# A change to a kernel

A Trainium2 kernel in raw Bass. Each change is traced through the code before it is run; then its result is given, and at the end why.

## The inputs

From the reference program:

~~~python
D_MODEL = 1024
BATCH = 1
SEQ = 512
DEPTH = 1
DEC_BATCH = 8
DEC_SEQ = 8
PAST_LEN = 4096
PAGE_SIZE = 128
BRANCH_W = 512
CHUNK = 128
GM_GROUPS = 8
GM_HD = BRANCH_W // GM_GROUPS
RW_HEADS = 8
RW_HD = BRANCH_W // RW_HEADS
RW_W_LORA = 64
RW_A_LORA = 64
RW_G_LORA = 128
RW_COLS = 3 * BRANCH_W + RW_W_LORA + RW_A_LORA + RW_G_LORA
XA_HEADS = 4
XA_HD = BRANCH_W // XA_HEADS
N_MEM = 256
N_BRANCH = 3
IN_COLS = 2 * BRANCH_W + RW_COLS + BRANCH_W + N_BRANCH * D_MODEL
IN_SPLITS = (BRANCH_W, 2 * BRANCH_W, 2 * BRANCH_W + RW_COLS, 3 * BRANCH_W + RW_COLS)
RW_SPLITS = (BRANCH_W, 2 * BRANCH_W, 3 * BRANCH_W, 3 * BRANCH_W + RW_W_LORA,
             3 * BRANCH_W + RW_W_LORA + RW_A_LORA)
N_GROUPS = 4
EXP_PER_GROUP = 8
EXP_TOPK = 2
EXP_FF = 512
RMS_EPS = 1e-6
LN_EPS = 1e-5
GN_EPS = 64e-5
kernel_name = "hybrid_gmlp_rwkv7_memxattn_hiermoe_step"
~~~

The reference program's inputs, by name, type and shape:

~~~text
x_prompt: float32 [1, 512, 1024]
x_sample: float32 [8, 8, 1024]
state_rwkv_S: float32 [1, 8, 8, 64, 64]
state_rwkv_shift: float32 [1, 8, 1792]
cache_mem_k: float32 [1, 8, 256, 4, 128]
cache_mem_v: float32 [1, 8, 256, 4, 128]
mem_prompt: float32 [1, 256, 1024]
norm1_g: float32 [1, 1024]
w_in: float32 [1, 1024, 6400]
gate_b: float32 [1, 3072]
gm_ln_g: float32 [1, 512]
gm_ln_b: float32 [1, 512]
gm_ws: float32 [1, 8, 128, 128]
gm_bs: float32 [1, 8, 128]
rw_mu: float32 [1, 1792]
rw_w0: float32 [1, 512]
rw_w2: float32 [1, 64, 512]
rw_a0: float32 [1, 512]
rw_a2: float32 [1, 64, 512]
rw_g2: float32 [1, 128, 512]
rw_k_k: float32 [1, 512]
rw_k_a: float32 [1, 512]
rw_r_k: float32 [1, 8, 64]
rw_lnx_g: float32 [1, 512]
rw_lnx_b: float32 [1, 512]
xa_wk: float32 [1, 1024, 512]
xa_wv: float32 [1, 1024, 512]
w_branch: float32 [1, 3, 512, 1024]
w_out: float32 [1, 1024, 1024]
norm2_g: float32 [1, 1024]
rg_w: float32 [1, 1024, 4]
rg_b: float32 [1, 4]
re_w: float32 [1, 4, 1024, 8]
re_b: float32 [1, 4, 8]
e_wg: float32 [1, 4, 8, 1024, 512]
e_wu: float32 [1, 4, 8, 1024, 512]
e_wd: float32 [1, 4, 8, 512, 1024]
final_g: float32 [1024]
~~~

## The kernel

This version passes the check below. Parts that the changes do not touch are left out, as marked.

~~~python
from contextlib import ExitStack
import concourse.bass as bass
import concourse.mybir as mybir
import numpy as np
from concourse.alu_op_type import AluOpType as ALU
ACT = mybir.ActivationFunctionType
AX = mybir.AxisListType
F32 = mybir.dt.float32
F32R = mybir.dt.float32r
I32 = mybir.dt.int32
U32 = mybir.dt.uint32
D = 1024
KD = D // 128
SEQ = 512
DB, DS = 8, 8
NS = DB * DS
NT = SEQ + NS
W = 512
NB = W // 128
# ... lines 20 to 24 left out
HD = 64
CH = 128
GG = 8
NM = 256
XH = 4
NG, NE = 4, 8
EX = NG * NE
# ... lines 32 to 46 left out
    def __init__(self, sem, names, ahead=0):
        self.sem, self.names, self.at, self.ahead = sem, list(names), {}, ahead
# ... lines 49 to 52 left out
    def done(self, instruction, name):
        assert self.names[self.next % len(self.names)] == name, (self.names[self.next % len(self.names)], name)
        self.next += 1
        instruction.then_inc(self.sem, 1)
    def wait(self, engine, name, i=0):
        value = i * len(self.names) + (self.ahead * len(self.names) + self.at[name])
        if isinstance(i, int):
            engine.wait_ge(self.sem, value)
        else:
            await_round(engine, self.sem, value)
# ... lines 63 to 66 left out
        self.engine, self.sem, self.base, self.n = engine, sem, 0, 0
# ... lines 68 to 80 left out
    def add(kind, src, width, parts, tiles=KD):
# ... lines 82 to 99 left out
def build(nc, x_prompt, x_sample, state_rwkv_S, state_rwkv_shift, cache_mem_k, cache_mem_v, mem_prompt,
# ... lines 101 to 106 left out
    with ctx:
# ... lines 108 to 113 left out
        def sb(name, shape, dtype=F32, at=None):
            n = 4
            for s in shape[1:]:
                n *= s
            return nc.alloc_sbuf_tensor_at(name, shape, dtype, offset=place(n) if at is None else at)
        def sem(name):
            return ctx.enter_context(nc.semaphore(name))
        banks8 = ctx.enter_context(nc.psum_tensor("bank", [128, 8, 512], F32))
        psum = [banks8[:, b, :] for b in range(8)]
# ... lines 123 to 133 left out
        ident = sb("ident", [128, 128])
        i64 = sb("i64", [128, 64])
        ones = sb("ones", [128, 128])
        before = sb("before", [128, 128])
# ... lines 138 to 160 left out
        o_xa = sb("o_xa", [128, NB, NT], F32, z + 18432)
        z3 = z + 27648
# ... lines 163 to 165 left out
        rows = sb("rows", [P_OK, 128], F32, z3 + 28672)
# ... lines 167 to 176 left out
        w2 = sb("w2a2", [128, W], F32, zs + 27904)
        g2 = sb("g2", [128, W], F32, zs + 29952)
# ... lines 179 to 212 left out
        ug = sb("ug", [128, 5, W], F32, z3)
        vg = sb("vg", [128, 5, W], F32, z3 + 10240)
        wn = sb("wn", [128, GG, CH], F32, z3 + 20480)
        wt = sb("wt", [128, GG, CH], F32, z3 + 24576)
        wsn = sb("wsn", [NS, GG, NS], F32, z3 + 28672)
        wst = sb("wst", [NS, GG, NS], F32, z3 + 30720)
        lng = sb("lng", [128, 2, W], F32, z3 + 32768)
# ... lines 220 to 231 stand in the diff
        prob = sb("prob", [128, XH, NM], F32, z3 + 47104)
        prt = sb("prt", [128, XH * 2, 128], F32, z3 + 51200)
        smx = sb("smx", [128, 4, XH], F32, z3 + 55296)
        assert z3 + 55360 <= 229368
# ... lines 236 to 321 left out
        kinds = [u[0] for u in units]
        first_unit = {k: kinds.index(k) for k in kinds}
        x_loaded = [sem(f"xrows{t}_loaded") for t in range(5)]
# ... lines 325 to 331 stand in the diff
        consts_ready = sem("consts_ready")
        Steps.constant = consts_ready
        hi_ready, lo_ready, unit_used = sem("hi_ready"), sem("lo_ready"), sem("unit_used")
# ... lines 335 to 356 left out
        dve_r = Steps(sem("dve_r"), ["prev"] + [("mixed", b) for b in MIX[0:6]] + [("sum", b) for b in range(NB)] + ["floor", "norm"]
                      + [("kkn", 0), ("b0", 0), ("kkn", 1), ("b0", 1), ("mixed", 0), ("kkn", 2), ("b0", 2), ("mixed", 1)]
                      + [("kkn", 3), ("b0", 3), ("mixed", 2), ("mixed", 3)] + [(w, b) for w in ("kf", "rk") for b in range(NB)]
                      + [("done", b) for b in range(NB)] + ["ends", "last"] + [("mixed", b) for b in range(8, 12)])
        pool_r = Steps(sem("pool_r"), [("last", b) for b in MIX])
# ... lines 362 to 383 left out
        dve_st = Steps(sem("dve_st"), ["bw"] + [("spread", b) for b in range(NB)] + [("s", 0)]
                       + [("scale", b) for b in range(NB)] + [("s", c) for c in range(1, NC)])
        pe_gn = Steps(sem("pe_gn"), [("mean", 0), ("bonus", 0), ("var", 0), ("scale", 0), ("g", 0), ("bonus", 1), ("g", 1),
                                     ("mean", 1, 0), ("mean", 1, 1), ("var", 1), ("scale", 1, 0), ("scale", 1, 1)])
# ... lines 388 to 394 left out
        act_g = Steps(sem("act_g"), ["w0", "w1", "ws", "root"] + [("o", t) for t in range(5)])
        dve_g = Steps(sem("dve_g"), ["var"] + [("vn", t) for t in range(5)] + [("o", t) for t in range(5)])
        pool_g = Steps(sem("pool_g"), ["zero", "causal"])
# ... lines 398 to 406 stand in the diff
        act_m = Steps(sem("act_m"), [("oh", n) for n in range(3)] + [("mh", d) for d in range(KD)])
        dve_m = Steps(sem("dve_m"), [("ol", n) for n in range(3)] + [("ml", d) for d in range(KD)])
        w_in_v = w_in[0].rearrange("(k p) n -> p k n", p=128)
# ... lines 410 to 426 left out
        dve_t = Steps(sem("dve_t"), ["sumsq", "ms", "rstd", "lg", "dg", "sel", "places", "rows", "lists", "addr", "de", "c12", "tab"])
        pool_t = Steps(sem("pool_t"), ["far", "rows", "xg"])
# ... lines 429 to 439 left out
        def moe_sp(sp):
# ... lines 441 to 447 left out
            sp.dma_start(fgb[:, :], final_g.rearrange("(a d) -> a d", a=1).to_broadcast([128, D])).then_inc(fg_loaded, 16)
# ... lines 449 to 474 left out
            for t in range(4):
                dve_f.wait(sp, ("y", t))
                sp.dma_start(y_prompt[0, 128 * t:128 * t + 128, :], h[:, t, :]).then_inc(stored, 16)
            dve_f.wait(sp, ("y", 4))
            sp.dma_start(y_sample.rearrange("b t d -> (b t) d"), h[0:NS, 4, :]).then_inc(stored, 16)
            sp.wait_ge(stored, 16 * (6 + NB + 5))
# ... lines 481 to 519 left out
        def out_act(act, c):
# ... lines 521 to 529 left out
            for t, (_, tn) in enumerate(TILES):
# ... lines 531 to 538 left out
                act_o.done(act.activation(sqj[0:tn, :], h[0:tn, t, 256 * c:256 * c + 256], ACT.Square,
                                          accum_out=ssqp[0:tn, c, t:t + 1]), ("sq", c, t))
# ... lines 541 to 581 left out
        def moe_pe(pe):
# ... lines 583 to 591 left out
            dve_t.wait(pe, "rows")
# ... lines 593 to 674 left out
        def moe_dve(dve, seq):
            pool_t.wait(dve, "rows")
# ... lines 677 to 696 left out
            def top(src, n):
                for t in range(5):
                    last = dve.max(mx[n][:, t, :], src[:, t, :])
                seq(last)
                for t in range(5):
                    last = dve.max_index(mi[n][:, t, :], mx[n][:, t, :], src[:, t, :])
# ... lines 703 to 714 left out
            for k in range(2):
                last = dve.scalar_tensor_tensor(eid[:, k, :], ix[:, 0, :], float(NE), ix[:, 1 + k, :], ALU.mult, ALU.add)
            seq(last)
            for k in range(2):
                last = dve.tensor_tensor(oh12[:, k, :, :], iota5(EX), wide(eid[:, k, :], EX), ALU.is_equal)
# ... lines 720 to 791 left out
        def moe_pool(pool, seq):
# ... lines 793 to 798 left out
            for n in range(2):
                for k in range(2):
                    last = pool.iota(row_i[:, n, k, :], [[256 * (n + 1), 5]], base=2 + 2 * n * k, channel_multiplier=2 * (n + 1))
# ... lines 802 to 840 left out
        def general_sp(sp):
            pe_m.wait(sp, ("d", EX - 1))
            with sp.If(some_overflow(sp)):
                with sp.Fori(0, EX) as e:
                    for n in range(3):
                        src = (wgu[n] if n < 2 else wdn)[bass.ds(e, 1)].rearrange("a p k f -> (a p) k f")
                        sp.dma_start(slots[n][:, :].rearrange("p (k n) -> p k n", k=4 if n < 2 else 2), src).then_inc(more_loaded, 16)
# ... lines 848 to 906 left out
        def _(sp):
            def load_unit(u):
# ... lines 909 to 922 left out
                src = {"in": w_in[0], "wk": xa_wk[0], "wv": xa_wv[0], "out": w_out[0]}[what]
# ... lines 924 to 929 left out
            def store(out, in_):
                sp.dma_start(out, in_).then_inc(stored, 16)
            for t in range(4):
                sp.dma_start(x_sb[:, t, :], x_prompt[0, 128 * t:128 * t + 128, :]).then_inc(x_loaded[t], 16)
                if t == 0:
                    sp.dma_start(g1b[:, :], norm1_g.to_broadcast([128, D])).then_inc(g1_loaded, 16)
# ... lines 936 to 941 left out
            for at, src in ((P_MU, rw_mu), (P_W0, rw_w0), (P_A0, rw_a0), (P_KK, rw_k_k), (P_KA, rw_k_a),
                            (P_RK, rw_r_k.rearrange("a h n -> a (h n)")), (P_GB, gate_b), (P_LG, rw_lnx_g), (P_LB, rw_lnx_b),
                            (P_G2, norm2_g)):
                v = src.rearrange("a (c p) -> (a c) p", p=128)
                sp.dma_start(rows[at:at + v.shape[0], :], v).then_inc(par_loaded, 16)
            sp.dma_start(okr[:, :], gm_bs[0]).then_inc(par_loaded, 16)
            load_units(1, 2, 3)
            for b in range(DB):
                sp.dma_start(bs_s[DS * b:DS * b + DS, :], gm_bs[0, :, 0:DS].rearrange("g t -> t g"),
# ... lines 951 to 962 left out
            sp.wait_ge(stored, 16 * (2 + NB))
# ... lines 964 to 967 left out
            sp.wait_ge(stored, 16 * (3 + NB))
            sp.dma_start(wn[:, :, :], gm_ws[0].rearrange("g t s -> t g s")).then_inc(gm_loaded, 16)
            sp.dma_start(lng[:, 0, :], gm_ln_g.to_broadcast([128, W])).then_inc(gm_loaded, 16)
            sp.dma_start(lng[:, 1, :], gm_ln_b.to_broadcast([128, W])).then_inc(gm_loaded, 16)
            pool_g.wait(sp, "zero")
            for b in range(DB):
                sp.dma_start(wsn[DS * b:DS * b + DS, :, DS * b:DS * b + DS],
                             gm_ws[0, :, 0:DS, 0:DS].rearrange("g t s -> t g s")).then_inc(diag_loaded, 16)
# ... lines 976 to 979 left out
            sp.wait_ge(stored, 16 * (4 + NB))
# ... lines 981 to 989 left out
            sp.dma_start(g2b[:, :], norm2_g.to_broadcast([128, D])).then_inc(g2_loaded, 16)
# ... lines 991 to 994 left out
            sp.dma_start(rb[:, 0:NG], rg_b.to_broadcast([128, NG])).then_inc(wr_loaded, 16)
            sp.dma_start(rb[:, NG:NG + EX], re_b.rearrange("a g e -> a (g e)").to_broadcast([128, EX])).then_inc(wr_loaded, 16)
            for n in range(2 * DB):
# ... lines 998 to 1009 stand in the diff
            sp.dma_start(tab_d.rearrange("(p n) a -> p (n a)", p=128), far[:, :]).then_inc(far_stored, 16)
            sp.wait_ge(unit_used, first_unit["out"])
            for t in range(4):
# ... lines 1013 to 1016 left out
        def _(pe):
            def unit(u):
# ... lines 1019 to 1025 left out
                if kind in ("rwkv", "q", "merge"):
                    def rows(tile0, wcols, nk, xh_, xl_, m):
# ... lines 1028 to 1037 left out
                    if kind == "merge":
                        b = (n // 2) % 3
                        rows(0, 0, KD, xn_(xnh), xn_(xnl), 0)
                        mm = rows(KD, 0, NB, lambda k, c: oh[:, NB * b + k, c], lambda k, c: ol[:, NB * b + k, c], 1)
                    else:
                        for m in range(2):
                            mm = rows(0, 128 * m, KD, xn_(xnh), xn_(xnl), m)
# ... lines 1045 to 1172 left out
            def scores(it):
                pair_ = PAIRS[it]
                if it == 0:
                    dve_r.wait(pe, "last")
# ... lines 1177 to 1196 left out
            def level(c, n):
                a, t, last = place_of[c][1], sx[set_of[c]], levels_of[c] - 1
# ... lines 1199 to 1266 left out
            def each_sample(bank, x, terms):
                for b in range(NB):
# ... lines 1269 to 1272 left out
                    for t in range(DB):
                        for p in (0, 64):
                            mm = pe.matmul(psum[bank][p:p + 64, 64 * b + DS * t:64 * b + DS * t + DS], s0t[p:p + 64, b, t, :],
                                           ra[p:p + 64, b, SMP, x, DS * t:DS * t + DS], start=False, stop=(t == DB - 1),
                                           skip_group_check=True)
# ... lines 1278 to 1290 left out
            def sample_s(b, bank):
                n = set_of[SMP]
                dve_st.wait(pe, ("scale", b))
                for lhs, rhs in ((us_t[:, b, :], bsp), (vb[n][:, 0, b, :], ksp)):
                    for p in (0, 64):
                        pe.matmul(psum[bank][p:p + 64, :], lhs[p:p + 64, :], rhs[p:p + 64, b, :, :], start=(rhs is bsp), stop=False,
                                  skip_group_check=True)
# ... lines 1298 to 1464 left out
            for g in range(GG):
                mm = pe.transpose(psum[2][0:NS, NS * g:NS * g + NS], wsn[:, g, :], ident[0:NS, 0:NS])
# ... lines 1467 to 1476 left out
            for t, (t0, tn) in enumerate(TILES):
# ... lines 1478 to 1480 left out
                for b in range(NB):
                    mm = pe.transpose(psum[t % 3][:, 128 * b:128 * b + tn], ug[0:tn, t, 128 * b:128 * b + 128],
                                      ident[0:tn, 0:tn])
# ... lines 1484 to 1489 left out
            for n, (m, g) in enumerate(MG):
                bank = psum[6 + n % 2]
                if n >= 2:
                    dve_x.wait(pe, ("lo", *MG[n - 2]))
                for k in range(4):
                    mm = pe.transpose(bank[:, 128 * k:128 * k + 128], mn[:, m, 512 * g + 128 * k:512 * g + 128 * k + 128],
                                      ident[:, :])
                pe_x.done(mm, ("mem", m, g))
            dve_x.wait(pe, ("lo", 1, 1))
# ... lines 1499 to 1502 left out
            for m in range(2):
                for x in range(XH):
                    mm = pe.transpose(psum[6 + m][:, 128 * x:128 * x + 128], kn[:, m, 128 * x:128 * x + 128], ident[:, :])
                pe_x.done(mm, f"kt{m}")
            act_x.wait(pe, "kt1")
            def score(t, t0, tn):
                for x in range(XH):
                    mm = pe.matmul(psum[x // 2][0:tn, NM * (x % 2):NM * (x % 2) + NM], qt[:, x, t0:t0 + tn], ktm[:, x, :],
                                   start=True, stop=True)
                pe_x.done(mm, ("score", t))
            for t in range(4):
                if t >= 1:
                    act_x.wait(pe, ("p", t - 1))
                    dve_x.wait(pe, ("max", t - 1))
                score(t, 128 * t, 128)
                idle_products(pe, 5, 18)
                dve_x.wait(pe, ("p", t))
                for n in range(8):
                    mm = pe.transpose(psum[2 + n // 4][:, 128 * (n % 4):128 * (n % 4) + 128],
                                      prob[:, n // 2, 128 * (n % 2):128 * (n % 2) + 128], ident[:, :])
                pe_x.done(mm, ("turned", t))
                act_x.wait(pe, ("turned", t))
                dve_x.wait(pe, ("turned", t))
                for x in range(XH):
                    for m in range(2):
                        mm = pe.matmul(psum[4][:, 128 * x:128 * x + 128], vn[:, m, 128 * x:128 * x + 128],
                                       prt[:, 2 * x + m, :], start=(m == 0), stop=(m == 1))
                pe_x.done(mm, ("o", t))
# ... lines 1531 to 1565 stand in the diff
            units_of("merge")
            dve_m.wait(pe, ("ml", KD - 2))
            units_of("out")
            moe_pe(pe)
# ... lines 1570 to 1582 left out
        def unit_low(u):
            _, _, _, c0, c1, tiles = units[u]
            return low[:, u % 4, 0:tiles * (c1 - c0)].rearrange("p (k n) -> p k n", n=c1 - c0)
        def loads_of(u):
# ... lines 1587 to 1592 stand in the diff
        def _(act):
            seq = Sequence(act, act_seq)
            upto = split_plan()
            def split(u):
# ... lines 1597 to 1599 left out
                act.activation(unit_high(u), unit_raw(u), ACT.Copy).then_inc(hi_ready, 1)
            dve_n1.wait(act, "clear")
            act_n1.done(act.activation(rstd[:, 6:7], rstd[:, 7:8], ACT.Sqrt), "table")
            def root(t):
                tn = TILES[t][1]
                act.wait_ge(x_loaded[t], 16)
                act_n1.done(act.activation(xq[0:tn, :], x_sb[0:tn, t, :], ACT.Square, accum_out=ssq[0:tn, t:t + 1]), ("sq", t))
                act_n1.wait(act, ("sq", t))
                act_n1.done(act.activation(rstd[:, t:t + 1], ssq[:, t:t + 1], ACT.Sqrt, bias=rstd[:, 7:8], scale=1.0 / D), ("root", t))
            def high(t):
                t0, tn = TILES[t]
                for g in range(2):
                    pe_n1.wait(act, ("turned", t, g))
                    act_n1.done(act.activation(xnh[:, 4 * g:4 * g + 4, t0:t0 + tn],
                                               psum[(2 * t + g) % 7][:, :].rearrange("p (k n) -> p k n", n=128)[:, :, 0:tn],
                                               ACT.Copy), ("hi", t, g))
# ... lines 1616 to 1625 left out
            act_n1.done(act.activation(par[:, 0:P_OK], psum[7][:, 0:P_OK], ACT.Copy), "par")
            act_n1.done(act.activation(bs_t[:, :], psum[7][:, 128:128 + GG], ACT.Copy), "bs")
            dve_n1.wait(act, "ok")
            def keep(b):
# ... lines 1630 to 1635 left out
                act.activation(mix[n % 2][:, 0:SEQ], pt[:, b, 1:SEQ + 1], ACT.Copy, scale=keep_)
                act_r.done(act.activation(mix[n % 2][:, SEQ:NT].rearrange("p (s t) -> p s t", t=DS), samples(b)[:, :, 1:DS + 1],
                                          ACT.Copy, scale=keep_), ("t", b))
            def decay_or_rate(n):
# ... lines 1640 to 1642 left out
                act.activation(dst[b][:, 0:SEQ], psum[6][:, :], ACT.Sigmoid, bias=par[:, c + b:c + b + 1])
                act_r.done(act.activation(dst[b][:, SEQ:NT], psum[7][:, 0:NS], ACT.Sigmoid, bias=par[:, c + b:c + b + 1]), (w, b))
            def square(b):
                dve_r.wait(act, ("mixed", NB + b))
                act_r.done(act.activation(sq[b][:, :], pt[:, NB + b, 0:NT], ACT.Square, scale=par[:, P_KK + b:P_KK + b + 1]), ("sq", b))
            for u in range(RWKV_UNITS):
                upto(min(u + 3, RWKV_UNITS), split)
                act.wait_ge(unit_used, u + 1)
                act.activation(two(pt[:, ROW0[u], 1:SEQ + 1]), rwkv_pair(u, 0)[:, :, 0:256], ACT.Copy)
                act_evac.done(act.activation(samples(ROW0[u])[:, :, 1:DS + 1],
                                             rwkv_pair(u, 0)[:, 1, 256:320].rearrange("p (s t) -> p s t", t=DS), ACT.Copy), u)
# ... lines 1654 to 1682 left out
                elif u == 4:
                    for b in range(NB):
                        dve_r.wait(act, ("b0", b))
                        act_r.done(act.activation(aa[b][:, :], aa[b][:, :], ACT.Identity, bias=par[:, P_OK + b:P_OK + b + 1],
                                                  scale=par[:, P_KA + b:P_KA + b + 1]), ("m", b))
# ... lines 1688 to 1692 left out
            def power(c, n):
# ... lines 1694 to 1697 left out
                if n < levels_of[c] - 2:
                    last = act.activation(t[:, 1:3, :, :], halves(2 * a), ACT.Copy)
                else:
                    last = act.activation(t[:, 2, :, :], halves(2 * a)[:, 1], ACT.Copy)
# ... lines 1702 to 1713 left out
            def turned_kt(it):
                pe_turn.wait(act, ("kt", it))
                for a, c in enumerate(PAIRS[it]):
                    last = act.activation(kt[set_of[c]][:, :, :], halves(5)[:, a], ACT.Copy)
                act_turn.done(last, ("kt", it))
            for it in range(ROUNDS):
# ... lines 1720 to 1722 left out
                for n in range(6):
# ... lines 1724 to 1769 left out
                    if it == 4:
# ... lines 1771 to 1776 left out
                        elif n == 4:
                            dve_gn.wait(act, ("unit", 0))
                            for b in range(NB):
                                last = act.activation(o_rw[:, b, 0:256], o_rw[:, b, 0:256], ACT.Identity,
                                                      bias=par[:, P_LB + b:P_LB + b + 1], scale=par[:, P_LG + b:P_LG + b + 1])
                            act_gn.done(last, ("affine", 0))
            pe_st.wait(act, "sfin")
            act_st.done(act.activation(sfin[:, :, :], heads3(psum[6][:, 0:256]), ACT.Copy), "sfin")
# ... lines 1785 to 1789 left out
            for n in range(2):
                dve_gn.wait(act, ("unit", 1, n))
                for b in (2 * n, 2 * n + 1):
                    last = act.activation(o_rw[:, b, 256:NT], o_rw[:, b, 256:NT], ACT.Identity,
                                          bias=par[:, P_LB + b:P_LB + b + 1], scale=par[:, P_LG + b:P_LG + b + 1])
                act_gn.done(last, ("affine", 1, n))
            for u in range(first_unit["u"], first_unit["v"] + 2):
                upto(u + 3, split)
                act.wait_ge(unit_used, u + 1)
                if u == first_unit["u"]:
                    act.wait_ge(stored, 16 * (3 + NB))
# ... lines 1801 to 1807 left out
            for n in range(2):
                pe_g.wait(act, f"w{n}")
                act_g.done(act.activation(wt[:, 4 * n:4 * n + 4, :], psum[n][:, :].rearrange("p (g n) -> p g n", n=128),
                                          ACT.Copy), f"w{n}")
            pe_g.wait(act, "ws")
            act_g.done(act.activation(wst[:, :, :], psum[2][0:NS, :].rearrange("p (g n) -> p g n", n=NS), ACT.Copy), "ws")
            dve_g.wait(act, "var")
            act_g.done(act.activation(mv[:, :, 1], mv[:, :, 1], ACT.Sqrt), "root")
            for t, (t0, tn) in enumerate(TILES):
                pe_g.wait(act, ("turned", t))
                act_g.done(act.activation(o_gm[:, :, t0:t0 + tn],
                                          psum[t % 3][:, :].rearrange("p (b n) -> p b n", n=128)[:, :, 0:tn], ACT.Copy), ("o", t))
            for u in range(first_unit["q"], first_unit["q"] + 2):
# ... lines 1821 to 1823 left out
                act.activation(two(qt[:, 2 * n, 0:SEQ]), prompt_of(u, 0), ACT.Copy)
                act_evac.done(act.activation(qt[:, 2 * n, SEQ:NT], sample_of(u, 0), ACT.Copy), u)
            for n, (m, g) in enumerate(MG):
                pe_x.wait(act, ("mem", m, g))
                act_x.done(act.activation(mth[:, 4 * g:4 * g + 4, 128 * m:128 * m + 128],
                                          psum[6 + n % 2][:, :].rearrange("p (k n) -> p k n", n=128), ACT.Copy), ("hi", m, g))
            for u in range(first_unit["wk"], first_unit["wv"] + 2):
                upto(min(u + 3, len(units)), split)
                if kinds[u] == "wk":
                    act.wait_ge(unit_used, u + 1)
                    act_evac.done(act.activation(kn[:, :, units[u][3]:units[u][4]],
                                                 psum[4 * (u % 2)][:, :].rearrange("p (m n) -> p m n", n=256), ACT.Copy), u)
            for m in range(2):
# ... lines 1837 to 1850 stand in the diff
                pe_x.wait(act, ("o", t))
                act_x.done(act.activation(o_xa[:, :, 128 * t:128 * t + 128],
                                          psum[4][:, :].rearrange("p (x t) -> p x t", t=128), ACT.Copy), ("o", t))
            for b in range(DB):
# ... lines 1855 to 1865 stand in the diff
                act_m.done(act.activation(oh[:, NB * n:NB * n + NB, :], o[:, :, :], ACT.Copy), ("oh", n))
            for u in range(first_unit["merge"], first_unit["out"]):
                upto(min(u + 3, len(units)), split)
# ... lines 1869 to 1871 left out
                bias = par[:, P_GB + KD * b + d:P_GB + KD * b + d + 1]
                if n >= 2:
                    dve_evac.wait(act, u - 2)
                act.activation(two(gate[n % 2][:, 0:SEQ]), prompt_of(u, 0), ACT.Sigmoid, bias=bias)
                act_evac.done(act.activation(gate[n % 2][:, SEQ:NT], sample_of(u, 0), ACT.Sigmoid, bias=bias), u)
                if b == 2:
                    dve_evac.wait(act, u)
                    act_m.done(act.activation(mh[:, d, :], mt[:, d, :], ACT.Copy), ("mh", d))
# ... lines 1880 to 1884 left out
        def _(dve):
# ... lines 1886 to 1894 left out
            def normed(t):
                tn = TILES[t][1]
                act_n1.wait(dve, ("root", t))
                seq(dve.reciprocal(rstd[:, t:t + 1], rstd[:, t:t + 1]))
# ... lines 1899 to 1922 left out
            for b in range(RB):
                last = dve.tensor_copy(samples(b)[:, :, 0], psum[6][:, DB * b:DB * b + DB])
            dve_r.done(last, "prev")
            def row9(ap):
                return ap.rearrange("p (c n) -> p c n", n=C)
            def mixed(b):
                t, mu = mix[MIX.index(b) % 2], par[:, P_MU + b:P_MU + b + 1]
                act_r.wait(dve, ("t", b))
                pool_r.wait(dve, ("last", b))
# ... lines 1932 to 1965 left out
                    dve_r.done(dve.tensor_tensor(bb[:, b, :], bb[:, b, :], sig[b][:, :], ALU.mult), ("done", b))
# ... lines 1967 to 2067 left out
            for it in range(ROUNDS):
# ... lines 2069 to 2075 left out
                for n in range(6):
# ... lines 2077 to 2096 left out
                    if it == 4:
# ... lines 2098 to 2110 left out
                        elif n == 4:
                            pe_gn.wait(dve, ("scale", 0))
# ... lines 2113 to 2130 left out
            dve_gn.done(dve.reciprocal(gnr[1][:, :, :], gnr[1][:, :, :]), ("inverse", 1))
            for n in range(2):
                pe_gn.wait(dve, ("scale", 1, n))
# ... lines 2134 to 2152 left out
            seq(dve.reciprocal(mv[:, :, 1], mv[:, :, 1]))
# ... lines 2154 to 2158 left out
            for t, (_, tn) in enumerate(TILES):
# ... lines 2160 to 2162 left out
                bias = (bs_s if t == 4 else bs_t)[0:tn, :].unsqueeze(2).to_broadcast([tn, GG, HD])
                seq(dve.tensor_tensor(heads3(gtmp[0:tn, :]), heads3(psum[3 + t][0:tn, :]), bias, ALU.add))
                dve_g.done(dve.tensor_tensor(ug[0:tn, t, :], ug[0:tn, t, :], gtmp[0:tn, :], ALU.mult), ("o", t))
            for u in range(first_unit["q"], first_unit["q"] + 2):
                upto(u + 3, split)
                dve.wait_ge(unit_used, u + 1)
                if u == first_unit["q"]:
                    act_g.wait(dve, ("o", 4))
                    dve.wait_ge(stored, 16 * (4 + NB))
                n = units[u][1]
                dve.tensor_copy(two(qt[:, 2 * n + 1, 0:SEQ]), prompt_of(u, 1))
                dve_evac.done(dve.tensor_copy(qt[:, 2 * n + 1, SEQ:NT], sample_of(u, 1)), u)
            for n, (m, g) in enumerate(MG):
                act_x.wait(dve, ("hi", m, g))
                cut = (slice(None), slice(4 * g, 4 * g + 4), slice(128 * m, 128 * m + 128))
                dve_x.done(dve.tensor_tensor(mtl[cut], psum[6 + n % 2][:, :].rearrange("p (k n) -> p k n", n=128),
                                             mth[cut].bitcast(F32), ALU.subtract), ("lo", m, g))
            for u in range(first_unit["wk"], first_unit["wv"] + 2):
                upto(min(u + 3, len(units)), split)
                if kinds[u] == "wv":
# ... lines 2183 to 2203 stand in the diff
            for x in range(XH):
                last = dve.tensor_copy(qm[:, x, :].rearrange("p (b n) -> p b n", n=NS + DS)[:, :, 0:DS],
                                       qt[:, x, SEQ:NT].rearrange("p (b n) -> p b n", n=DS))
            dve_x.done(last, "qm")
            for b in range(DB):
# ... lines 2209 to 2218 stand in the diff
                                             ALU.subtract), ("ol", n))
            for u in range(first_unit["merge"], first_unit["out"]):
                upto(min(u + 3, len(units)), split)
                act_evac.wait(dve, u)
# ... lines 2223 to 2229 left out
                dve.tensor_tensor(two(dst[:, 0:SEQ]), two(gate[n % 2][:, 0:SEQ]), prompt_of(u, 1), ALU.mult)
                last = dve.tensor_tensor(dst[:, SEQ:NT], gate[n % 2][:, SEQ:NT], sample_of(u, 1), ALU.mult)
                if b > 0:
                    seq(last)
                    last = dve.tensor_tensor(mt[:, d, :], mt[:, d, :], prod[:, :], ALU.add)
                dve_evac.done(last, u)
# ... lines 2236 to 2245 left out
            dve_o.done(dve.tensor_tensor(wr[:, :, :], wr[:, :, :], par[:, P_G2:P_G2 + KD].unsqueeze(2).to_broadcast([128, KD, NG + EX]),
# ... lines 2247 to 2255 left out
        def _(pool):
# ... lines 2257 to 2260 left out
            seq(pool.memset(ident[:, :], 0.0))
            select(ident[:, :], [[-1, 128]], 0, 1, ALU.not_equal, 1.0)
# ... lines 2263 to 2273 left out
            for p in (0, 64):
                select(own[p:p + 64, :], [[-DS, DB]], 0, 1, ALU.is_ge, 0.0)
                select(own[p:p + 64, :], [[DS, DB]], DS - 1, -1, ALU.is_ge, 0.0)
            for m, sign, op in ((low_s, 1, ALU.is_gt), (up[:, :, 1, :], -1, ALU.is_gt), (up[:, :, 0, :], -1, ALU.is_ge)):
# ... lines 2278 to 2280 left out
                seq(pool.tensor_tensor(m[:, 1, :].rearrange("p (b s) -> p b s", s=DS), m[:, 0, :].rearrange("p (b s) -> p b s", s=DS),
                                       own[:, :].unsqueeze(2).to_broadcast([128, DB, DS]), ALU.mult))
            seq(pool.memset(restart[:, :], 1.0))
            seq(pool.memset(restart[:, 0:SEQ:C], 0.0))
            pool.memset(restart[:, SEQ:NT:DS], 0.0).then_inc(consts_ready, 1)
            pe_r.wait(pool, "shift_in")
            pool.memset(e1[:, :, 0:NC * (C + 1):C + 1], 1.0).then_inc(ones_ready, 1)
            pool.memset(e1[:, :, NC * (C + 1):E1W:DS + 1], 1.0).then_inc(ones_ready, 1)
            for b in MIX:
                u, m = unit_of_row[b]
                (dve_evac if m else act_evac).wait(pool, u)
                pool_r.done(pool.tensor_copy(ends_p[:, b, :], pt[:, b, SEQ:585:9]), ("last", b))
            dve_gn.wait(pool, ("o", 1, 1))
            pool.wait_ge(stored, 16 * (3 + NB))
            pool_g.done(pool.memset(wsn[:, :, :], 0.0), "zero")
            pool.wait_ge(gm_loaded, 16 * (3 + DB))
            seq(pool.affine_select(out=wn[:, :, :], in_=wn[:, :, :], compare_op=ALU.is_ge, fill=0.0, base=0,
                                   pattern=[[0, GG], [-1, CH]], channel_multiplier=1))
# ... lines 2299 to 2304 stand in the diff
        "rw_a2", "rw_g2", "rw_k_k", "rw_k_a", "rw_r_k", "rw_lnx_g", "rw_lnx_b", "xa_wk", "xa_wv", "w_branch",
        "w_out", "norm2_g", "rg_w", "rg_b", "re_w", "re_b", "e_wg", "e_wu", "e_wd", "final_g"]
_OUTS = [(1, SEQ, D), (DB, DS, D), (1, 1, 2 * NB, HD, HD), (1, 1, RW), (1, 1, NM, XH, 128), (1, 1, NM, XH, 128),
         (1, DB, 2 * NB, HD, HD), (1, DB, RW), (1, DB, DS, W)]
# ... lines 2309 to 2324 left out
~~~

## The check

Each version is built for the chip and then run in the instruction-level simulator with its race detector on. The run must end, and the outputs must be finite and agree with the reference within bounds. A version can fail by a data race, a semaphore race, a deadlock, NaN or inf, wrong values, a read of memory that it has not written, or a refusal by the build. The simulator fills memory that was never written with NaN and refuses most reads of bytes that still belong to an earlier tile.

## Change 1, to the kernel above

~~~diff
--- before.py
+++ after.py
@@ -220,12 +220,14 @@
         bst = sb("bst", [128, 5, 6], F32, z3 + 36864)
         mv = sb("mv", [128, 5, 2], F32, z3 + 36992)
         gtmp = sb("gtmp", [128, W], F32, z3 + 37056)
+        KVS = 6
         qt = sb("qt", [128, XH, NT], F32, z3)
         mn = sb("mn", [128, 2, D], F32, z3 + 9216)
         qm = sb("qm", [128, XH, NT], F32, z3 + 9216)
         mth = sb("mth", [128, KD, NM], F32R, z3 + 18432)
         mtl = sb("mtl", [128, KD, NM], F32R, z3 + 26624)
-        kvs = sb("kvs", [128, 4, 2, W], F32, z3 + 18432)
+        kvs = sb("kvs", [128, KVS, 2, W], F32, z3 + 18432)
+        prm = sb("prm", [128, 2 * XH, NT], F32, z3)
         kn = sb("kn", [128, 2, W], F32, z3 + 34816)
         vn = sb("vn", [128, 2, W], F32, z3 + 38912)
         ktm = sb("ktm", [128, XH, NM], F32, z3 + 43008)
@@ -325,7 +327,8 @@
         g1_loaded, par_loaded = sem("g1_loaded"), sem("par_loaded")
         rw_loaded, gm_loaded, diag_loaded, mem_loaded = sem("rw_loaded"), sem("gm_loaded"), sem("diag_loaded"), sem("mem_loaded")
         s0_loaded, x2_loaded = sem("s0_loaded"), sem("x2_loaded")
-        kv_loaded = [sem(f"kv_loaded{n}") for n in range(4)]
+        kv_loaded = [sem(f"kv_loaded{n}") for n in range(KVS)]
+        prm_clear = sem("prm_clear")
         slot_loaded = [sem(f"slot{n}_loaded") for n in range(4)]
         stored = sem("stored")
         pool_seq, act_seq, dve_seq = sem("pool_seq"), sem("act_seq"), sem("dve_seq")
@@ -398,9 +401,9 @@
         MG = [(m, g) for m in range(2) for g in range(2)]
         pe_x = Steps(sem("pe_x"), [("mem", *x) for x in MG] + ["kt0", "kt1"]
                      + [(w, t) for t in range(4) for w in ("score", "turned", "o")]
-                     + [("skt", b) for b in range(DB)] + ["sscore"] + ["sturned"])
+                     + [("skt", b) for b in range(DB)] + ["sscore", "sturned", "sback"])
         act_x = Steps(sem("act_x"), [("hi", *x) for x in MG] + ["kt0", "kt1"] + [(w, t) for t in range(4) for w in ("p", "turned", "o")]
-                      + [("skt", b) for b in range(DB)] + ["sp", "sturned", "so"])
+                      + [("skt", b) for b in range(DB)] + ["sp", "sturned", "sv", "so"])
         pe_v = Steps(sem("pe_v"), [("v", b) for b in range(DB)])
         dve_x = Steps(sem("dve_x"), [("lo", *x) for x in MG] + [(w, t) for t in range(4) for w in ("max", "p", "turned")]
                       + ["qm"] + [("skt", b) for b in range(DB)] + ["smax", "sp", "sturned"])
@@ -998,12 +1001,17 @@
                 src = (cache_mem_k if n < DB else cache_mem_v)[0, n % DB].rearrange("(m p) h d -> p m (h d)", p=128)
                 if n == 0:
                     sp.wait_ge(unit_used, first_unit["wv"] + 2)
-                if n >= 4:
-                    if n - 4 < DB:
-                        pe_x.wait(sp, ("skt", n - 4))
+                elif n == 4:
+                    pe_x.wait(sp, "kt1")
+                    sp.wait_ge(stored, 16 * (6 + NB))
+                elif n == 5:
+                    pe_x.wait(sp, ("o", 3))
+                elif n >= KVS:
+                    if n - KVS < DB:
+                        pe_x.wait(sp, ("skt", n - KVS))
                     else:
-                        pe_v.wait(sp, ("v", n - 4 - DB))
-                sp.dma_start(kvs[:, n % 4, :, :], src).then_inc(kv_loaded[n % 4], 16)
+                        pe_v.wait(sp, ("v", n - KVS - DB))
+                sp.dma_start(kvs[:, n % KVS, :, :], src).then_inc(kv_loaded[n % KVS], 16)
             for u in range(21, len(units)):
                 load_unit(u)
             pool_t.wait(sp, "far")
@@ -1531,35 +1539,42 @@
             act_x.wait(pe, ("o", 3))
             dve_x.wait(pe, "qm")
             for b in range(DB):
-                pe.wait_ge(kv_loaded[b % 4], 16 * (b // 4 + 1))
+                pe.wait_ge(kv_loaded[b % KVS], 16 * (b // KVS + 1))
                 if b >= 1:
                     act_x.wait(pe, ("skt", b - 1))
                     dve_x.wait(pe, ("skt", b - 1))
                 for x in range(XH):
                     for m in range(2):
                         mm = pe.transpose(psum[6 + x // 2][:, NM * (x % 2) + 128 * m:NM * (x % 2) + 128 * m + 128],
-                                          kvs[:, b % 4, m, 128 * x:128 * x + 128], ident[:, :])
+                                          kvs[:, b % KVS, m, 128 * x:128 * x + 128], ident[:, :])
                 pe_x.done(mm, ("skt", b))
                 act_x.wait(pe, ("skt", b))
                 dve_x.wait(pe, ("skt", b))
                 for x in range(XH):
-                    mm = pe.matmul(psum[x // 2][0:NS, NM * (x % 2):NM * (x % 2) + NM], qm[:, x, NS * b:NS * b + NS],
-                                   ktm[:, x, :], start=(b == 0 and x % 2 == 0), stop=(b == DB - 1), skip_group_check=True)
+                    mm = pe.matmul(psum[0][64 * (x % 2):64 * (x % 2) + 64, NM * (x // 2):NM * (x // 2) + NM], qm[:, x, NS * b:NS * b + NS],
+                                   ktm[:, x, :], start=(b == 0 and x // 2 == 0), stop=(b == DB - 1), skip_group_check=True)
             pe_x.done(mm, "sscore")
             idle_products(pe, 5, 18)
             dve_x.wait(pe, "sp")
-            for n in range(8):
-                mm = pe.transpose(psum[2][:, NS * n:NS * n + NS], prob[0:NS, n // 2, 128 * (n % 2):128 * (n % 2) + 128],
-                                  ident[0:NS, 0:NS])
+            for n in range(4):
+                mm = pe.transpose(psum[2 + n // 2][:, 128 * (n % 2):128 * (n % 2) + 128], prob[:, n // 2, 128 * (n % 2):128 * (n % 2) + 128],
+                                  ident[:, :])
             pe_x.done(mm, "sturned")
             act_x.wait(pe, "sturned")
+            dve_x.wait(pe, "sturned")
             for b in range(DB):
-                pe.wait_ge(kv_loaded[b % 4], 16 * (b // 4 + 3))
-                for x in range(XH):
-                    for m in range(2):
-                        mm = pe.matmul(psum[4][:, NS * x + DS * b:NS * x + DS * b + DS], kvs[:, b % 4, m, 128 * x:128 * x + 128],
-                                       prt[:, 2 * x + m, DS * b:DS * b + DS], start=(m == 0), stop=(m == 1))
+                n = DB + b
+                pe.wait_ge(kv_loaded[n % KVS], 16 * (n // KVS + 1))
+                for m in range(2):
+                    for x in range(XH):
+                        mm = pe.matmul(psum[4][64 * (x % 2):64 * (x % 2) + 64, 128 * (x // 2):128 * (x // 2) + 128],
+                                       prm[:, XH * m + x, NS * b:NS * b + NS], kvs[:, n % KVS, m, 128 * x:128 * x + 128],
+                                       start=(b == 0 and m == 0 and x // 2 == 0), stop=(b == DB - 1 and m == 1), skip_group_check=True)
                 pe_v.done(mm, ("v", b))
+            act_x.wait(pe, "sv")
+            for g in range(2):
+                mm = pe.transpose(psum[6][:, 128 * g:128 * g + 128], prob[:, 0, 128 * g:128 * g + 128], ident[:, :])
+            pe_x.done(mm, "sback")
             idle_products(pe, 5, 40)
             act_x.wait(pe, "so")
             dve_m.wait(pe, ("ol", 2))
@@ -1587,6 +1602,10 @@
             return sum(16 * (2 if kinds[n] == "merge" else 1) for n in range(u % 4, u + 1, 4))
         def samples(b):
             return pt[:, b, SEQ + 1:585].rearrange("p (s t) -> p s t", t=DS + 1)
+        def own_rows(m, g):
+            return prm[:, XH * m + 2 * g:XH * m + 2 * g + 2, :].rearrange("p x (b n) -> p x b n", n=NS + DS)[:, :, :, 0:DS]
+        def turned_rows(m, g):
+            return psum[2 + g][:, 128 * m:128 * m + 128].rearrange("p (x b t) -> p x b t", x=2, t=DS)
         def heads3(ap):
             return ap.rearrange("p (h n) -> p h n", n=64)
         @block.scalar
@@ -1837,14 +1856,14 @@
                 pe_x.wait(act, f"kt{m}")
                 act_x.done(act.activation(ktm[:, :, 128 * m:128 * m + 128],
                                           psum[6 + m][:, :].rearrange("p (x n) -> p x n", n=128), ACT.Copy), f"kt{m}")
-            def exps(name, tn):
+            def exps(name, rows):
                 dve_x.wait(act, ("max", name) if name is not None else "smax")
-                for x in range(XH):
-                    e = act.activation(prob[0:tn, x, :], psum[x // 2][0:tn, NM * (x % 2):NM * (x % 2) + NM], ACT.Exp,
-                                       bias=smx[0:tn, 1, x:x + 1], scale=128 ** -0.5, accum_out=smx[0:tn, 2, x:x + 1])
+                for x in range(rows):
+                    e = act.activation(prob[:, x, :], psum[x // 2][:, NM * (x % 2):NM * (x % 2) + NM], ACT.Exp,
+                                       bias=smx[:, 1, x:x + 1], scale=128 ** -0.5, accum_out=smx[:, 2, x:x + 1])
                 act_x.done(e, ("p", name) if name is not None else "sp")
             for t in range(4):
-                exps(t, 128)
+                exps(t, XH)
                 pe_x.wait(act, ("turned", t))
                 act_x.done(act.activation(prt[:, 0:4, :], psum[2][:, :].rearrange("p (n t) -> p n t", t=128), ACT.Copy),
                            ("turned", t))
@@ -1855,11 +1874,16 @@
                 pe_x.wait(act, ("skt", b))
                 act_x.done(act.activation(ktm[:, 0:2, :], psum[6][:, :].rearrange("p (x n) -> p x n", n=NM), ACT.Copy),
                            ("skt", b))
-            exps(None, NS)
+            exps(None, XH // 2)
             pe_x.wait(act, "sturned")
-            act_x.done(act.activation(prt[:, :, 0:NS], psum[2][:, :].rearrange("p (n t) -> p n t", t=NS), ACT.Copy), "sturned")
+            act.wait_ge(prm_clear, 1)
+            for m in range(2):
+                last = act.activation(own_rows(m, 0), turned_rows(m, 0), ACT.Copy)
+            act_x.done(last, "sturned")
             pe_v.wait(act, ("v", DB - 1))
-            act_x.done(act.activation(o_xa[:, :, SEQ:NT], psum[4][:, 0:XH * NS].rearrange("p (x t) -> p x t", t=NS),
+            act_x.done(act.activation(prob[:, 0, :], psum[4][:, 0:256], ACT.Copy), "sv")
+            pe_x.wait(act, "sback")
+            act_x.done(act.activation(o_xa[:, :, SEQ:NT], psum[6][:, 0:XH * NS].rearrange("p (x t) -> p x t", t=NS),
                                       ACT.Copy), "so")
             act_x.wait(act, "so")
             for n, o in enumerate((o_gm, o_rw, o_xa)):
@@ -2183,21 +2207,20 @@
                     dve.wait_ge(unit_used, u + 1)
                     dve_evac.done(dve.tensor_copy(vn[:, :, units[u][3]:units[u][4]],
                                                   psum[4 * (u % 2)][:, :].rearrange("p (m n) -> p m n", n=256)), u)
-            def maxima(tn, name):
-                for g in range(2):
-                    last = dve.tensor_reduce(smx[0:tn, 0, 2 * g:2 * g + 2],
-                                             psum[g][0:tn, :].rearrange("p (x n) -> p x n", n=NM), AX.X, ALU.max)
+            def maxima(rows, name):
+                for g in range(rows // 2):
+                    last = dve.tensor_reduce(smx[:, 0, 2 * g:2 * g + 2], psum[g][:, :].rearrange("p (x n) -> p x n", n=NM), AX.X, ALU.max)
                 seq(last)
-                dve_x.done(dve.tensor_scalar(smx[0:tn, 1, :], smx[0:tn, 0, :], -(128 ** -0.5), None, ALU.mult), name)
-            def normalise(tn, name):
-                seq(dve.reciprocal(smx[0:tn, 3, :], smx[0:tn, 2, :]))
-                dve_x.done(dve.tensor_tensor(prob[0:tn, :, :], prob[0:tn, :, :],
-                                             smx[0:tn, 3, :].unsqueeze(2).to_broadcast([tn, XH, NM]), ALU.mult), name)
+                dve_x.done(dve.tensor_scalar(smx[:, 1, 0:rows], smx[:, 0, 0:rows], -(128 ** -0.5), None, ALU.mult), name)
+            def normalise(rows, name):
+                seq(dve.reciprocal(smx[:, 3, 0:rows], smx[:, 2, 0:rows]))
+                dve_x.done(dve.tensor_tensor(prob[:, 0:rows, :], prob[:, 0:rows, :],
+                                             smx[:, 3, 0:rows].unsqueeze(2).to_broadcast([128, rows, NM]), ALU.mult), name)
             for t in range(4):
                 pe_x.wait(dve, ("score", t))
-                maxima(128, ("max", t))
+                maxima(XH, ("max", t))
                 act_x.wait(dve, ("p", t))
-                normalise(128, ("p", t))
+                normalise(XH, ("p", t))
                 pe_x.wait(dve, ("turned", t))
                 dve_x.done(dve.tensor_copy(prt[:, 4:8, :], psum[3][:, :].rearrange("p (n t) -> p n t", t=128)), ("turned", t))
             seq(dve.memset(qm[:, :, :], 0.0))
@@ -2209,10 +2232,14 @@
                 pe_x.wait(dve, ("skt", b))
                 dve_x.done(dve.tensor_copy(ktm[:, 2:4, :], psum[7][:, :].rearrange("p (x n) -> p x n", n=NM)), ("skt", b))
             pe_x.wait(dve, "sscore")
-            maxima(NS, "smax")
+            maxima(XH // 2, "smax")
             act_x.wait(dve, "sp")
-            normalise(NS, "sp")
-            dve_x.done(dve.tensor_copy(smx[0:NS, 0, :], smx[0:NS, 1, :]), "sturned")
+            normalise(XH // 2, "sp")
+            pe_x.wait(dve, "sturned")
+            dve.wait_ge(prm_clear, 1)
+            for m in range(2):
+                last = dve.tensor_copy(own_rows(m, 1), turned_rows(m, 1))
+            dve_x.done(last, "sturned")
             for n, o in enumerate((o_gm, o_rw, o_xa)):
                 act_m.wait(dve, ("oh", n))
                 dve_m.done(dve.tensor_tensor(ol[:, NB * n:NB * n + NB, :], o[:, :, :], oh[:, NB * n:NB * n + NB, :].bitcast(F32),
@@ -2299,6 +2326,8 @@
             pool.wait_ge(diag_loaded, 16 * DB)
             pool_g.done(pool.affine_select(out=wsn[:, :, :], in_=wsn[:, :, :], compare_op=ALU.is_ge, fill=0.0, base=0,
                                            pattern=[[0, GG], [-1, NS]], channel_multiplier=1), "causal")
+            dve_x.wait(pool, "qm")
+            pool.memset(prm[:, 0:XH, :], 0.0).then_inc(prm_clear, 1)
             moe_pool(pool, seq)
 _INS = ["x_prompt", "x_sample", "state_rwkv_S", "state_rwkv_shift", "cache_mem_k", "cache_mem_v", "mem_prompt",
         "norm1_g", "w_in", "gate_b", "gm_ln_g", "gm_ln_b", "gm_ws", "gm_bs", "rw_mu", "rw_w0", "rw_w2", "rw_a0",
~~~

### Trace

1. The hunks in order.
- SBUF: `kvs` goes from 4 to `KVS = 6` slots at z3+18432; new `prm` [128, 8, 576] F32 at z3.
- Semaphores: six `kv_loaded`, new `prm_clear`.
- Step lists: `pe_x` gains "sback", `act_x` gains "sv".
- SP: new waits for n = 4, n = 5 and n ≥ 6; slot `n % KVS`.
- PE: sample scores packed into `psum[0]` on 128 partitions; four transposes into `psum[2]` and `psum[3]`; the value product takes `prm` as stationary into `psum[4]`; two transposes into `psum[6]`.
- Helpers `own_rows` and `turned_rows`.
- ACT: `exps` over rows; copies into `prm`; "sv" writes `prob[:, 0, :]`; "so" reads `psum[6]`.
- DVE: `maxima` and `normalise` over rows; copies into `prm`.
- Pool: `memset(prm[:, 0:XH, :], 0.0)` after "qm".

2. Layout in bytes from z3. One `kvs` slot is 2·512·4 = 4096 bytes, so six slots cover 18432 to 43008.
- Slot 4 is 34816–38912, which is `kn`. Slot 5 is 38912–43008, which is `vn`. `ktm` starts at 43008 and is untouched.
- `prm` is 8·576·4 = 18432 bytes, covering 0–18432.
- Each plane is 2304 bytes. Planes 0–3 cover 0–9216, the bytes of `qt`. Planes 4–7 cover 9216–18432, the bytes of `qm` (earlier `mn`, 9216–17408).
- Nothing grows past the asserted end.

3. Can slots 4 and 5 be loaded too early?
- n = 4 waits on `pe_x` "kt1", the last PE read of `kn`, and on `stored ≥ 16*(6+NB)` = 160.
- The count: the end waits for `16*(6+NB+5)`, the five `y` stores come last, so 6+NB stores precede them. A value of 160 therefore means all of them have completed. Whether the stores of `kn` and `vn` are issued before this loop on SP lies in lines left out.
- n = 5 waits on ("o", 3), the last matmul reading `vn`, and comes after the `stored` wait in SP program order. Both slots are guarded.

4. Slot rotation and `kv_loaded` values.
- K loads: n = 0..5 use slots 0..5. n = 6 and 7 use slots 0 and 1 after ("skt", 0) and ("skt", 1).
- V loads: n = 8..13 use slots 2, 3, 4, 5, 0, 1 after ("skt", 2..7). n = 14 and 15 use slots 2 and 3 after ("v", 0) and ("v", 1).
- PE waits: b = 0 on slot 0 ≥ 16; b = 7 on slot 1 ≥ 32. n = 8 on slot 2 ≥ 32; n = 12 on slot 0 ≥ 48 (loads 0, 6, 12); n = 15 on slot 3 ≥ 48 (loads 3, 9, 15).
- Each reload waits for the reader of the previous load, so one DMA at a time is in flight per semaphore. No cycle arises, since ("v", 0) needs only n = 8.

5. Score accumulation.
- x = 0 writes partitions 0–63, columns 0–255, with start. x = 1 writes partitions 64–127 with start. x = 2 and x = 3 write columns 256–511 without start.
- The Trainium skill, "PSUM — Partial Sum Buffer", states that a first matmul clears the written-bits of the whole bank on the quadrants it writes, and that a later one overwrites where the bit is clear. So x = 2 and x = 3 overwrite at b = 0, and later b add.
- The groups sharing quadrants use disjoint columns, as that page requires.
- Partition 64·(x%2)+token, column half x//2, holds head x. `maxima(2)` reduces `psum[0]` to `smx[:, 0, 0:2]`, and `exps` rows 0 and 1 read the two halves. The layout is consistent.

6. The "sturned" transposes. n maps to `prob[:, g, 128m:...]` and `psum[2+g][:, 128m:...]`, with columns (x%2, b, t). `own_rows(m, g)` selects planes 4m+2g and 4m+2g+1, columns 72b..72b+7. ACT reads bank 2 and DVE reads bank 3, both after `pe_x` "sturned". The planes differ per engine: ACT writes 0, 1, 4, 5 and DVE writes 2, 3, 6, 7.

7. Who writes the rest of `prm`? PE reads `prm[:, XH*m + x, 64b:64b+64]`, all 64 columns. The copies fill only columns 72b..72b+7.
- b = 0 reads 0–63 with own columns 0–7. b = 1 reads 64–127 with own columns 72–79. b = 7 reads 448–511 with own columns 504–511.
- The other 56 columns of each window must be zero.
- For m = 0 the Pool memset clears planes 0–3. For m = 1, planes 4–7, no instruction clears anything under the name `prm`.

8. What do those bytes hold? Plane 4+x is byte for byte `qm[:, x, :]`, with the same 2304-byte pitch.
- DVE ran `memset(qm, 0.0)` and then copied into columns 72b..72b+7 only. Those are exactly the columns `own_rows(1, g)` overwrites.
- The bytes are therefore zero and the arithmetic is right.
- They were last written as `qm`, however, and never as `prm`. The simulator refuses most reads of bytes that still belong to an earlier tile.
- The first such read is at b = 0, m = 1, x = 0: `prm[:, 4, 0:64]`, whose columns 8–63 still belong to `qm`. This occurs on every schedule.

9. Ordering around `prm`.
- The memset overwrites `qt` after `dve_x` "qm". That increment rides on the last DVE copy from `qt`.
- PE's last read of `qt` is ("score", 3), which DVE waited on before "qm".
- ACT and DVE wait on `prm_clear ≥ 1`, which has a single increment.
- The writes over `qm` follow "sturned", later on PE than "sscore", the last read of `qm`.
- PE waits on both "sturned" steps before the value product. No race appears here.

10. The tail.
- `psum[4]` was last read at `act_x` ("o", 3), which PE waited on. Start is set for x = 0 and x = 1 at b = 0, m = 0, and the column halves are disjoint.
- "sv" writes `prob[:, 0, :]` after ("v", 7), hence after the transposes that read it.
- "sback" writes `psum[6]` after "sv", and ACT's last read of that bank was ("skt", 7).
- Column 128g+64·(x%2)+t equals 64x+t, which matches the "so" rearrange.
- The step names follow the issue order in both lists.

11. Engine and memory legality. Pool touches SBUF only. The matmul outputs start at partition 0 or 64, with 64 stationary columns and at most 256 moving columns. Nothing printed calls for a refusal by the build.

12. Weighing. The semaphores, slots, banks and indices close. The only open fault is step 8: the stationary read of planes 4–7 takes bytes written only as `qm`. The values would be correct, so neither NaN nor wrong numbers are expected. The forecast is that the simulator refuses the read at the first m = 1 matmul of the value product.

Verdict before the run: it reads memory that it has not written, or goes out of bounds (chance of passing: 17 in 100).

### Result

The version read memory that it had not written, or went out of bounds.

~~~text
RuntimeError: Attempt to read data for sbuf tensor prm_153 (id: 110) accessed memory that's potentially conflicting with
  - qm_149 (line 118, 
~~~

## Trying a fix

Step 8 found it: `prm_153` is the tensor read and `qm_149` the one still holding the bytes; the message is cut after line 118. Planes 4–7 must be read under the name that wrote them, so `qm` serves m = 1, keeping its zeros.

~~~diff
--- before.py
+++ after.py
@@ -228,5 +228,5 @@
         mtl = sb("mtl", [128, KD, NM], F32R, z3 + 26624)
         kvs = sb("kvs", [128, KVS, 2, W], F32, z3 + 18432)
-        prm = sb("prm", [128, 2 * XH, NT], F32, z3)
+        prm = sb("prm", [128, XH, NT], F32, z3)
         kn = sb("kn", [128, 2, W], F32, z3 + 34816)
         vn = sb("vn", [128, 2, W], F32, z3 + 38912)
@@ -1569,5 +1569,5 @@
                     for x in range(XH):
                         mm = pe.matmul(psum[4][64 * (x % 2):64 * (x % 2) + 64, 128 * (x // 2):128 * (x // 2) + 128],
-                                       prm[:, XH * m + x, NS * b:NS * b + NS], kvs[:, n % KVS, m, 128 * x:128 * x + 128],
+                                       (prm, qm)[m][:, x, NS * b:NS * b + NS], kvs[:, n % KVS, m, 128 * x:128 * x + 128],
                                        start=(b == 0 and m == 0 and x // 2 == 0), stop=(b == DB - 1 and m == 1), skip_group_check=True)
                 pe_v.done(mm, ("v", b))
@@ -1604,5 +1604,5 @@
             return pt[:, b, SEQ + 1:585].rearrange("p (s t) -> p s t", t=DS + 1)
         def own_rows(m, g):
-            return prm[:, XH * m + 2 * g:XH * m + 2 * g + 2, :].rearrange("p x (b n) -> p x b n", n=NS + DS)[:, :, :, 0:DS]
+            return (prm, qm)[m][:, 2 * g:2 * g + 2, :].rearrange("p x (b n) -> p x b n", n=NS + DS)[:, :, :, 0:DS]
         def turned_rows(m, g):
             return psum[2 + g][:, 128 * m:128 * m + 128].rearrange("p (x b t) -> p x b t", x=2, t=DS)
~~~

Every byte that the value product reads is now written under the name it is read by: `prm` by the Pool memset and the m = 0 copies, `qm` by the DVE memset and the m = 1 copies. Addresses, waits and counts stay as they were, and no space is added. The remaining risk is a fault that the refusal hid in the value product or in the "sback" tail, which the trace found sound. Chance of passing: 87 in 100.

The patched version passed the check.

The run confirms that the simulator accepts the reads once m = 1 uses `qm`; it settles nothing about a chip. The program does the same as before: addresses, waits and values are unchanged, and only the check is quiet. The six slots and the packed layout of the change stay, with no order added. "must be read under the name that wrote them" goes too far: a clear of planes 4–7 as `prm` after "sscore" would also supply the ownership, provided the m = 1 copies waited for it.

## Why change 1 failed

The deciding rule is the simulator's, and the message shows it at work: most reads of bytes that still belong to an earlier tile are refused, this matmul's among them. Before the change the value product read `prt`, whose columns `prt[:, :, 0:NS]` were all written under that name.

By the code, only the checker objects: the 56 columns hold the memset's zeros, and `dve_x.wait(pe, "qm")` orders that memset before the read. A chip run of either version: not run.

The trace in hindsight. Step 8 decided it, after step 7 showed that the Pool memset leaves planes 4–7 uncleared under `prm`.

Step 3 rested on left-out lines for the stores of `kn` and `vn` and said so. The matmul named in steps 8 and 12 follows from PE's issue order and is likely; the printed part of the message does not confirm it.

The trace named no second fault. The patched version differs only in the names by which planes 4–7 are written and read, and in the shorter `prm`. Its pass shows no fault, in the simulator's run, in the slot guards of steps 3 and 4, the accumulation of steps 5 and 10 or the ordering of step 9. It also agrees with step 8's claim that the leftover bytes are zeros.

To carry over. When a new SBUF tensor is placed over older tensors' bytes and is cleared only in part, list the columns each read takes and check that each was written under the name it is read by.
